# A change to a kernel

A Trainium2 kernel in Tile for eight cores. Each change is traced through the code before it is run; then its result is given, and at the end why.

## The inputs

From the reference program:

~~~python
D_MODEL = 1024
BATCH = 1
SEQ = 512
DEPTH = 1
CHUNK = 64
NORM_EPS = 1e-6
N_HEADS_A = 4
HEAD_DIM_A = 128
KEY_DIM_A = N_HEADS_A * HEAD_DIM_A
VAL_DIM_A = N_HEADS_A * HEAD_DIM_A
CONV_WIDTH = 4
CONV_DIM = 2 * KEY_DIM_A + VAL_DIM_A
N_Q_HEADS_B = 8
N_KV_HEADS_B = 2
GQA_GROUP = N_Q_HEADS_B // N_KV_HEADS_B
HEAD_DIM_B = 64
Q_DIM_B = N_Q_HEADS_B * HEAD_DIM_B
KV_DIM_B = N_KV_HEADS_B * HEAD_DIM_B
WINDOW = 128
WINDOW_CHUNKS = WINDOW // CHUNK
IN_PROJ_WIDTHS = (CONV_DIM, VAL_DIM_A, N_HEADS_A, N_HEADS_A, Q_DIM_B, KV_DIM_B, KV_DIM_B, D_MODEL, D_MODEL)
IN_PROJ_DIM = sum(IN_PROJ_WIDTHS)
N_EXPERT_GROUPS = 4
EXPERTS_PER_GROUP = 4
N_EXPERTS = N_EXPERT_GROUPS * EXPERTS_PER_GROUP
TOP_K_IN_GROUP = 2
D_FF_EXPERT = 256
kernel_name = "hybrid_deltanet_swa_hmoe_block"
_drawn_inputs = setup_float32
def setup_float32(seed: int = 0) -> dict:
    key = jax.random.key(0)
    ks = jax.random.split(key, 20)
    f32 = jnp.float32
    L = DEPTH
    def dense(k, shape, fan_in):
        return jax.random.normal(k, shape, f32) * fan_in ** -0.5
    def gain(k, shape):
        return 1.0 + 0.02 * jax.random.normal(k, shape, f32)
    dt = jnp.exp(jax.random.uniform(ks[5], (L, N_HEADS_A), f32, jnp.log(1e-3), jnp.log(1e-1)))
    return {
        "x": jax.random.normal(ks[0], (BATCH, SEQ, D_MODEL), f32),
        "norm_mix_w": gain(ks[1], (L, D_MODEL)),
        "w_in": dense(ks[2], (L, D_MODEL, IN_PROJ_DIM), D_MODEL),
        "conv_w": dense(ks[3], (L, CONV_WIDTH, CONV_DIM), CONV_WIDTH),
        "a_log": jnp.log(jax.random.uniform(ks[4], (L, N_HEADS_A), f32, 1.0, 16.0)),
        "dt_bias": dt + jnp.log(-jnp.expm1(-dt)),
        "delta_norm_w": gain(ks[6], (L, HEAD_DIM_A)),
        "sinks": 0.5 * jax.random.normal(ks[7], (L, N_Q_HEADS_B), f32),
        "w_out_a": dense(ks[8], (L, VAL_DIM_A, D_MODEL), VAL_DIM_A),
        "w_out_b": dense(ks[9], (L, Q_DIM_B, D_MODEL), Q_DIM_B),
        "w_out": dense(ks[10], (L, D_MODEL, D_MODEL), D_MODEL),
        "norm_ffn_w": gain(ks[11], (L, D_MODEL)),
        "w_router_group": dense(ks[12], (L, D_MODEL, N_EXPERT_GROUPS), D_MODEL),
        "b_router_group": 0.01 * jax.random.normal(ks[13], (L, N_EXPERT_GROUPS), f32),
        "w_router_expert": dense(ks[14], (L, D_MODEL, N_EXPERTS), D_MODEL),
        "b_router_expert": 0.01 * jax.random.normal(ks[15], (L, N_EXPERTS), f32),
        "w_gate": dense(ks[16], (L, N_EXPERTS, D_MODEL, D_FF_EXPERT), D_MODEL),
        "w_up": dense(ks[17], (L, N_EXPERTS, D_MODEL, D_FF_EXPERT), D_MODEL),
        "w_down": dense(ks[18], (L, N_EXPERTS, D_FF_EXPERT, D_MODEL), D_FF_EXPERT),
        "norm_final_w": gain(ks[19], (D_MODEL,)),
    }
def setup_float32(seed=0):
    import zlib
    import numpy as np
    out = dict(_drawn_inputs(seed))
    spreads = {}
    factors = {'norm_mix_w': 2.678,
     'delta_norm_w': 12.297,
     'sinks': 64.0,
     'b_router_group': 54.081,
     'b_router_expert': 38.696,
     'norm_final_w': 8.067,
     'norm_ffn_w': 8.0}
    for name, (base, spread) in spreads.items():
        noise = np.random.default_rng([zlib.crc32(name.encode()), seed]).standard_normal(out[name].shape)
        drawn = base * np.exp(spread * noise) if base else spread * noise
        out[name] = __import__('jax').numpy.asarray(drawn.astype(out[name].dtype))
    for name, factor in factors.items():
        out[name] = (out[name] * factor).astype(out[name].dtype)
    return out
def setup_inputs():
    return {k: jnp.asarray(v).astype(jnp.bfloat16) for k, v in setup_float32(0).items()}
~~~

## The kernel

This version passes the check below. Parts that the changes do not touch are left out, as marked.

~~~python
from concourse import mybir
import concourse.bass as bass
import numpy as np
import ml_dtypes
from concourse.libnrt import get_dma_mask_from_physical, logical_to_physical_core_id
f32 = mybir.dt.float32
f16 = mybir.dt.float16
bf = mybir.dt.bfloat16
A = mybir.AluOpType
AF = mybir.ActivationFunctionType
AX = mybir.AxisListType
NEG = -1e30
CAP = 32
def input_shard_spec():
    r8 = ("core_a", "core_b", "hbm")
    return {
        "a_log": (None, ("core_a", "core_b")),
        "dt_bias": (None, ("core_a", "core_b")),
        "sinks": (None, r8),
        "w_gate": (None, r8, None, None),
        "w_up": (None, r8, None, None),
        "w_down": (None, r8, None, None),
    }
def _consts():
# ... lines 25 to 41 left out
    return np.concatenate([ident, tri, same, strict, b8.T, b8, strict & ~near, ind, i[:, None] >= CAP, np.tile(np.arange(64)[None, :] + 1, (128, 1)), dm, dm0], axis=1).astype(ml_dtypes.bfloat16)
def kernel(tc, ins, outs):
    nc = tc.nc
    V, S, G, T, Y = nc.vector, nc.scalar, nc.gpsimd, nc.tensor, nc.sync
# ... lines 46 to 51 left out
        name="percore")
    cb_d = nc.inline_tensor(cb_np, name="cbf16")
    w_in = ins["w_in"].rearrange("o (k p) c -> p (o k) c", p=128)
    with tc.sbuf_pool(name="sb", bufs=1) as pool, tc.sbuf_pool(name="tmp", bufs=3) as tmp:
        cnt = [0]
        pp = [tc.psum_pool(name="ps", bufs=8), {"c": 4, "f": 4}]
        pp.append(pp[0].__enter__())
        cur = [None]
        SHARE = {"g16": "xs0", "PT": "xs2", "zg": "wv", "sg2": "xs1", "qx": "xs2", "AT": "xs2x", "X": "wk", "kd": "sg1", "sg0": "wv", "wu": "xs3", "st": "wnb", "NT": "M", "N": "MT", "N2": "M2", "N2T": "M2T",
                 "Yy": "F", "F2": "Q", "zs": "eU"}
        PERSIST = set("rG rB rO rX0 rX1 nfr rC rY0 rY1 rY2 rY3 rF0 rF1 cb cf wob woa wo nw wr br wgu wdn onesb eps id16 xo ob4 yb16 wrf brf".split())
        def sb(shape, dt, name=None):
            cnt[0] += 1
            if name is None:
                nb = int(np.prod(shape[1:])) * (4 if dt == f32 else 2)
                return tmp.tile(shape, dt, name=f"t{cnt[0]}", tag=f"tmp{nb}", bufs=4 if nb == 2048 else 3)
            if name in PERSIST:
                return pool.tile(shape, dt, name=name)
            return cur[0].tile(shape, dt, name=name, tag=SHARE.get(name, name))
        def behind(a, b):
            tc.add_manual_dep(a.ins, b.ins.name, mybir.DependencyInfo(mybir.DependencyClass.NoSync, mybir.DependencyReason.DATA), reason="issue order")
        def ps(dt=f32, tag="c"):
            cnt[0] += 1
            n = 512 if dt == f32 else 1024
            return pp[2].tile([128, n], dt, name=f"p{cnt[0]}", tag=f"bank_{tag}", bufs=pp[1][tag])
        rG = sb([128, 8, 128], f16, "rG")
        rB = sb([128, 8, 64], f16, "rB")
        rO = sb([128, 8, 64], f16, "rO")
        rX = [sb([128, 8, 8 * c], f16, f"rX{i}") for i, c in enumerate((CAP, 64 - CAP))]
        rC = sb([64, 8, 2], f16, "rC")
        rY = [sb([128, 1024], bf, f"rY{i}") for i in range(4)]
        rF = [sb([64, 8, 512], bf, f"rF{i}") for i in range(2)]
        wz0 = pool.tile([128, 512], bf, name="wz0")
        V.memset(wz0[:], 0.0)
        for t in rF:
            (G if t is rF[0] else V).memset(t[:].bitcast(f32), 0.0)
        S.preload_act_table_set("natural_log_exp_and_others")
        with tc.collective(replica_groups=[list(range(8))],
                           shared_outs=[t[:] for t in (rG, rB, rO, rC, *rX, *rY, *rF)], sems=12) as cc:
            p1 = tc.sbuf_pool(name="p1", bufs=1)
            cur[0] = p1.__enter__()
            cb = sb([128, 1347], bf, "cb")
            xs = [sb([128, 1024], bf, f"xs{t}") for t in range(4)]
            for t in range(4):
                Y.dma_start(out=xs[t][:], in_=ins["x"].rearrange("o (t p) d -> p (o t) d", p=128)[:, t, :])
                if t == 0:
                    Y.dma_start(out=cb[:, 0:128], in_=cb_d[:, 0:128])
                    wnr = sb([1, 1024], bf, "wnr")
                    Y.dma_start(out=wnr[:], in_=ins["norm_mix_w"][:, :])
            wk = sb([128, 8, 128], bf, "wk")
            Y.dma_start(out=wk[:], in_=w_in[:, :, bass.ds(hd * 128 + 512, 128)])
            wav = sb([128, 8, 66], bf, "wav")
            with nc.allow_non_contiguous_dma(reason="small") if hasattr(nc, "allow_non_contiguous_dma") else _null():
                Y.dma_start(out=wav[:, :, 0:1], in_=w_in[:, :, bass.ds(hd + 2048, 1)])
                Y.dma_start(out=wav[:, :, 1:2], in_=w_in[:, :, bass.ds(hd + 2052, 1)])
            Y.dma_start(out=wav[:, :, 2:66], in_=w_in[:, :, bass.ds(kvg * 64 + 2696, 64)])
            cw = sb([128, 3, 4], bf, "cw")
            for n, off in ((1, 512), (2, 1024), (0, 0)):
                Y.dma_start(out=cw[:, n, :], in_=ins["conv_w"].rearrange("o j c -> c (o j)")[bass.ds(hd * 128 + off, 128), :])
            sc = sb([128, 3], bf, "sc")
            for n, nm in enumerate(("a_log", "dt_bias", "sinks")):
                Y.dma_start(out=sc[:, n:n + 1], in_=ins[nm][:, :].to_broadcast([128, 1]))
            Y.dma_start(out=cb[:, 128:898], in_=cb_d[:, 128:898])
            wv = sb([128, 8, 128], bf, "wv")
            Y.dma_start(out=wv[:], in_=w_in[:, :, bass.ds(hd * 128 + 1024, 128)])
            wqk = sb([128, 8, 128], bf, "wqk")
            Y.dma_start(out=wqk[:, :, 0:64], in_=w_in[:, :, bass.ds(pid * 64 + 2056, 64)])
            Y.dma_start(out=wqk[:, :, 64:128], in_=w_in[:, :, bass.ds(kvg * 64 + 2568, 64)])
            pcs = sb([128, 3], f32, "pcs")
            Y.dma_start(out=pcs[:], in_=r_slope[bass.ds(pid, 1), :].to_broadcast([128, 3]))
            wq = sb([128, 8, 128], bf, "wq")
            Y.dma_start(out=wq[:], in_=w_in[:, :, bass.ds(hd * 128, 128)])
            Y.dma_start(out=cb[:, 898:1347], in_=cb_d[:, 898:1347])
            wg = sb([128, 8, 256], bf, "wg")
            Y.dma_start(out=wg[:], in_=w_in[:, :, bass.ds(pid * 256 + 2824, 256)])
            wz = sb([128, 8, 128], bf, "wz")
            Y.dma_start(out=wz[:], in_=w_in[:, :, bass.ds(hd * 128 + 1536, 128)])
            dnw = sb([128, 1], bf, "dnw")
            Y.dma_start(out=dnw[:], in_=ins["delta_norm_w"].rearrange("o d -> d o"))
# ... lines 131 to 138 left out
            G.memset(xo[64:128, :], 0.0)
            Y.dma_start(out=xo[0:64, :], in_=ins["x"].rearrange("o t d -> (o t) d")[bass.ds(pid * 64, 64), :])
            nw = sb([128, 2, 8], bf, "nw")
            Y.dma_start(out=nw[:, 0, :], in_=ins["norm_ffn_w"].rearrange("o (k p) -> p (o k)", p=128))
            Y.dma_start(out=nw[:, 1, :], in_=ins["norm_final_w"].rearrange("(k p) -> p k", p=128))
            nfr = sb([64, 1024], bf, "nfr")
            Y.dma_start(out=nfr[:], in_=ins["norm_final_w"].rearrange("(o d) -> o d", o=1)[:, :].to_broadcast([64, 1024]))
            wr = sb([128, 8, 20], bf, "wr")
            Y.dma_start(out=wr[:, :, 0:4], in_=ins["w_router_group"].rearrange("o (k p) c -> p (o k) c", p=128))
            Y.dma_start(out=wr[:, :, 4:20], in_=ins["w_router_expert"].rearrange("o (k p) c -> p (o k) c", p=128))
            br = sb([64, 20], bf, "br")
            Y.dma_start(out=br[:, 0:4], in_=ins["b_router_group"][:, :].to_broadcast([64, 4]))
            Y.dma_start(out=br[:, 4:20], in_=ins["b_router_expert"][:, :].to_broadcast([64, 16]))
            for t in range(8):
                Y.dma_start(out=wo[:, t, :], in_=ins["w_out"].rearrange("o (k p) c -> p (o k) c", p=128)[:, t, :])
# ... lines 154 to 166 left out
            dmb, dm0b = cb[:, 963:1155], cb[:, 1155:1347]
            onesb = sb([128, 128], bf, "onesb")
            G.memset(onesb[:], 1.0)
            eps = sb([128, 1], f32, "eps")
            G.memset(eps[:], 1e-6)
            epq = sb([128, 1], f32, "epq")
            G.memset(epq[:], 1.28e-10)
            nones = sb([128, 128], bf, "nones")
            G.memset(nones[:], -1.0)
            id16 = sb([128, 128], f16, "id16")
            V.tensor_copy(out=id16[:], in_=idb)
            hx = [sb([128, 515], f16, f"hx{n}") for n in range(3)]
            for n in range(3):
                G.memset(hx[n][:, 0:3], 0.0)
            kbp = sb([128, 64 + 512], f16, "kbp")
            G.memset(kbp[:], 0.0)
            qbT = sb([128, 512], f16, "qbT")
            G.memset(qbT[64:128, :], 0.0)
            P = sb([128, 4, 256], f16, "P")
            G.memset(P[:, :, 0:64], 0.0)
            hT = sb([128, 8, 512], f16, "hT")
            ssq = sb([128, 4], f32, "ssq")
            rsd = sb([128, 4], f32, "rsd")
            rsB = sb([128, 512], f16, "rsB")
            pw = ps()
            for _ in range(7):
                T.matmul(pw[:], wz0[:, 0:128], wz0[:], start=True, stop=True)
            pw = ps()
            for k in range(8):
                T.matmul(pw[:, k:k + 1], wnr[0:1, k * 128:k * 128 + 128], onesb[0:1, 0:1], start=True, stop=True)
            wnc = sb([128, 8], f32, "wnc")
            V.tensor_scalar(out=wnc[:], in0=pw[:, 0:8], scalar1=1.0 / 16, scalar2=None, op0=A.mult)
            eps16 = sb([128, 1], f32, "eps16")
            V.memset(eps16[:], 1e-6 / 256)
            def square(t):
                junk = sb([128, 1024], f16)
                if t in (0, 2):
                    return S.activation(junk[:], xs[t][:], AF.Square, accum_out=ssq[:, t:t + 1])
                else:
                    return V.scalar_tensor_tensor(out=junk[:], in0=xs[t][:], scalar=1.0, in1=xs[t][:], op0=A.mult, op1=A.mult, accum_out=ssq[:, t:t + 1])
            def transp(h):
                pk = [ps(tag="cf"[h]) for _ in range(4)]
                for i in range(2):
                    t = 2 * h + i
                    for k in range(8):
                        T.matmul(pk[k // 2][:, (k % 2) * 256 + i * 128:(k % 2) * 256 + i * 128 + 128], xs[t][:, k * 128:k * 128 + 128], idb, start=True, stop=True)
                return pk
            def evac(h, pk):
                for j in range(4):
                    dst, src = hT[:, 2 * j:2 * j + 2, h * 256:h * 256 + 256], pk[j][:].rearrange("p (k c) -> p k c", k=2)
                    if j % 2 == 0:
                        v_ = V.tensor_tensor(out=dst, in0=src, in1=wnc[:, 2 * j:2 * j + 2].unsqueeze(2).to_broadcast([128, 2, 256]), op=A.mult)
                    else:
                        for k in range(2):
                            s_ = S.mul(dst[:, k, :], src[:, k, :], wnc[:, 2 * j + k:2 * j + k + 1])
                return v_, s_
            def rms(h):
                sl = slice(2 * h, 2 * h + 2)
                S.activation(rsd[:, sl], ssq[:, sl], AF.Ln, bias=eps16[:], scale=1.0 / (1024 * 256))
                S.activation(rsd[:, sl], rsd[:, sl], AF.Exp, scale=-0.5)
                D = sb([128, 2, 128], f16, f"Dd{h}")
                for i in range(2):
                    V.tensor_scalar(out=D[:, i, :], in0=id16[:], scalar1=rsd[:, 2 * h + i:2 * h + i + 1], scalar2=None, op0=A.mult)
                p = ps(tag="f")
                T.matmul(p[:, 0:256], onesb[:], D[:].rearrange("p i c -> p (i c)"), start=True, stop=True)
                V.tensor_copy(out=rsB[:, h * 256:h * 256 + 256], in_=p[:, 0:256])
            square(0)
            square(1)
            square(2)
            square(3)
            pk0 = transp(0)
            evac(0, pk0)
            rms(0)
            pk1 = transp(1)
            evac(1, pk1)
            rms(1)
            sinkf = sb([128, 1], f32, "sinkf")
            V.tensor_copy(out=sinkf[:], in_=sc[:, 2:3])
            dtf = sb([128, 1], f32, "dtf")
            V.tensor_copy(out=dtf[:], in_=sc[:, 1:2])
            nea = sb([128, 1], f32, "nea")
            S.activation(nea[:], sc[:, 0:1], AF.Exp)
            V.tensor_scalar(out=nea[:], in0=nea[:], scalar1=-1.0, scalar2=None, op0=A.mult)
            dnf = sb([128, 1], f32, "dnf")
            dg = sb([128, 12, 128], f16, "dg")
            for n in (1, 2, 0):
                for j in range(4):
                    (V if n == 1 and j % 2 == 0 else G).tensor_scalar(out=dg[:, n * 4 + j, :], in0=id16[:], scalar1=cw[:, n, j:j + 1], scalar2=None, op0=A.mult)
            slI = sb([128, 128], bf, "slI")
            G.tensor_scalar(out=slI[:], in0=idb, scalar1=pcs[:, 0:1], scalar2=None, op0=A.mult)
            f2 = "p t c -> p (t c)"
            def hk(k):
                return hT[:, k, :]
            def htok(t, k):
                return hT[:, k, t * 128:t * 128 + 128]
            def proj(w, tag):
                p = ps(tag=tag)
                for k in range(8):
                    T.matmul(p[:], w(k), hk(k), start=(k == 0), stop=(k == 7))
                return p
            def sigm(src, out):
                e = sb([128, 512], f32)
                S.activation(e[:], src, AF.Exp, scale=-1.0)
                S.activation(e[:], e[:], AF.Ln, bias=1.0)
                S.activation(out, e[:], AF.Exp, scale=-1.0)
            R = {}
            def conv(n, w, tag):
                p = proj(w, tag)
                V.tensor_tensor(out=hx[n][:, 3:515], in0=p[:], in1=rsB[:], op=A.mult)
                yield
                p2 = ps(tag=tag)
# ... lines 278 to 285 left out
            def bcol(c):
                return c.unsqueeze(2).to_broadcast([128, 4, 128])
            def expo(l, tag):
                p = ps(tag=tag)
                for n in range(2):
                    T.matmul(p[:], l, R["DT"][n][:].rearrange(f2), start=(n == 0), stop=(n == 1))
                return p
            def hilo(x, nm):
                n = x.shape[1]
                o = sb([128, 2 * n], f16, nm)
                V.tensor_copy(out=o[:, 0:n], in_=x)
                V.tensor_tensor(out=o[:, n:2 * n], in0=x, in1=o[:, 0:n], op=A.subtract)
                return o
            def bc(m):
                return m.unsqueeze(1).to_broadcast([128, 4, 128])
            def mat(nm):
                return sb([128, 4, 128], f16, nm)
            def th_ab():
                pab = ps(tag="f")
                for t in range(4):
                    for k in range(8):
                        T.matmul(pab[:, 66 * t:66 * t + 66], htok(t, k), wav[:, k, :], start=(k == 0), stop=(k == 7))
                pabv = pab[:, 0:264].rearrange("p (t c) -> p c t", c=66)
                yab = sb([128, 8], f32, "yab")
                V.scalar_tensor_tensor(out=yab[:, 0:4], in0=pabv[:, 0, :], scalar=-1.0, in1=rsd[:], op0=A.mult, op1=A.mult)
                V.tensor_tensor(out=yab[:, 4:8], in0=pabv[:, 1, :], in1=rsd[:], op=A.mult)
                V.tensor_scalar(out=yab[:, 4:8], in0=yab[:, 4:8], scalar1=dtf[:, 0:1], scalar2=None, op0=A.add)
                vbs = sb([128, 4, 64], f16, "vbs")
                R["vb"] = vbs
                aab = sb([128, 8], f32, "aab")
                V.scalar_tensor_tensor(out=aab[:], in0=yab[:], scalar=-1.0, in1=yab[:], op0=A.mult, op1=A.min)
                S.activation(aab[:], aab[:], AF.Exp)
                S.activation(aab[:], aab[:], AF.Ln, bias=1.0)
                spl = sb([128, 8], f32, "spl")
                V.scalar_tensor_tensor(out=spl[:], in0=yab[:], scalar=0.0, in1=aab[:], op0=A.max, op1=A.add)
                gl = sb([128, 4], f32, "gl")
                V.tensor_scalar(out=gl[:], in0=spl[:, 4:8], scalar1=nea[:, 0:1], scalar2=None, op0=A.mult)
                gs = hilo(gl[:], "gs")
                DT = [mat("DG0"), mat("DG1")]
                for t in range(4):
                    for n in range(2):
                        V.tensor_scalar(out=DT[n][:, t, :], in0=tri, scalar1=gs[:, 4 * n + t:4 * n + t + 1], scalar2=None, op0=A.mult)
                R["DT"] = DT
# ... lines 329 to 332 left out
                for n in range(2):
# ... lines 334 to 337 left out
                    for i in range(2):
                        t = 2 * n + i
                        S.activation(eL[:, t * 128:t * 128 + 128], pL[:, i * 128:i * 128 + 128], AF.Exp, bias=nsp[:, t:t + 1])
                R["eL"] = eL
                yield
                V.tensor_tensor(out=vbs[:], in0=pab[:, 0:264].rearrange("p (t c) -> p t c", c=66)[:, :, 2:66], in1=rsd[:].unsqueeze(2).to_broadcast([128, 4, 64]), op=A.mult)
                gi = sb([128, 8, 2], f16, "gi")
                V.tensor_tensor(out=gi[:], in0=gs[:].unsqueeze(2).to_broadcast([128, 8, 2]), in1=ind.unsqueeze(1).to_broadcast([128, 8, 2]), op=A.mult)
                pG = ps(tag="f")
                for n, (l, r, w) in enumerate(((tri, gs, 4), (blk, gs, 4), (onesb[:], gi, 8))):
                    rv = r[:] if w == 4 else r[:].rearrange("p a b -> p (a b)")
                    for h in range(2):
# ... lines 350 to 356 left out
                V.tensor_tensor(out=ex[:, 8:12], in0=cs[:, 4:8], in1=cs[:, 0:4], op=A.subtract)
                S.activation(ex[:, 0:4], spl[:, 0:4], AF.Exp, scale=-1.0)
                S.activation(ex[:, 4:8], cc_[:], AF.Exp)
                S.activation(ex[:, 8:12], ex[:, 8:12], AF.Exp)
                V.tensor_scalar(out=ex[:, 4:8], in0=ex[:, 4:8], scalar1=-1.0, scalar2=None, op0=A.mult)
                for e in range(2):
                    V.tensor_tensor(out=ex[:, 12 + 4 * e:16 + 4 * e], in0=ex[:, 8:12], in1=ind[:, e:e + 1].to_broadcast([128, 4]), op=A.mult)
                cd = sb([128, 8], f32, "cd")
                S.activation(cd[:], cs[:, 8:16], AF.Exp)
                R["ab"] = (ex, cd)
                yield
# ... lines 368 to 371 left out
            def th_k(h):
                tk = slice(h * 256, h * 256 + 256)
                ts = (2 * h, 2 * h + 1)
                def half(nm):
                    if nm not in hm_:
                        hm_[nm] = mat(nm)
                    return hm_[nm]
                def bc2(m):
                    return m.unsqueeze(1).to_broadcast([128, 2, 128])
                def mm(*terms):
                    p = ps()
                    for i, t in enumerate(ts):
                        for n, (l, r) in enumerate(terms):
                            lt = id16[:] if l is None else l[:, t, :]
                            rt = id16[:] if r is None else r[:, t, :]
                            T.matmul(p[:, i * 128:i * 128 + 128], lt, rt, start=(n == 0), stop=(n == len(terms) - 1))
                    return p
                def ev(p, nm, eng, plus=None):
                    m = half(nm)
                    dst = m[:, 2 * h:2 * h + 2, :].rearrange(f2)
                    if plus is not None:
                        V.tensor_tensor(out=dst, in0=p[:, 0:256], in1=plus[:, 2 * h:2 * h + 2, :].rearrange(f2), op=A.add)
                    elif eng == "v":
                        V.tensor_copy(out=dst, in_=p[:, 0:256])
                    else:
                        S.copy(dst, p[:, 0:256])
                    return m
                p = ps()
                for k in range(8):
                    T.matmul(p[:, 0:256], wk[:, k, :], hT[:, k, tk], start=(k == 0), stop=(k == 7))
                V.tensor_tensor(out=hx[1][:, 3 + h * 256:259 + h * 256], in0=p[:, 0:256], in1=rsB[:, tk], op=A.mult)
                yield
                p2 = ps()
                for j in range(4):
                    T.matmul(p2[:, 0:256], dg[:, 4 + j, :], hx[1][:, h * 256 + j:h * 256 + j + 256], start=(j == 0), stop=(j == 3))
                e = sb([128, 256], f32)
                S.activation(e[:], p2[:, 0:256], AF.Exp, scale=-1.0)
                S.activation(e[:], e[:], AF.Ln, bias=1.0)
                S.activation(e[:], e[:], AF.Exp, scale=-1.0)
                kr = sb([128, 256], f16)
                V.tensor_tensor(out=kr[:], in0=p2[:, 0:256], in1=e[:], op=A.mult)
                yield
                sq = sb([128, 256], bf)
                V.tensor_tensor(out=sq[:], in0=kr[:], in1=kr[:], op=A.mult)
                p = ps()
                T.matmul(p[:, 0:256], onesb[:], sq[:], start=True, stop=True)
                r = sb([128, 256], f32)
                S.activation(r[:], p[:, 0:256], AF.Ln, bias=eps[:])
                rr = sb([128, 256], f16)
                S.activation(rr[:], r[:], AF.Exp, scale=-0.5)
                V.tensor_tensor(out=kT[:, tk], in0=kr[:], in1=rr[:], op=A.mult)
                yield
                pkk = ps()
                for i, t in enumerate(ts):
                    T.matmul(pkk[:, i * 128:i * 128 + 128], kT[:, t * 128:t * 128 + 128], kT[:, t * 128:t * 128 + 128], start=True, stop=True)
                L16 = half("L16")
                Lh = L16[:, 2 * h:2 * h + 2, :]
                V.scalar_tensor_tensor(out=Lh.rearrange(f2), in0=pkk[:, 0:256], scalar=-1.0, in1=R["eL"][:, tk], op0=A.mult, op1=A.mult)
                ptr = ps(f16)
                for i, t in enumerate(ts):
                    T.transpose(ptr[:, i * 128:i * 128 + 128], L16[:, t, :], id16[:])
                M, MT, Lo, IM = half("M"), half("MT"), half("Lo"), half("IM")
                hs_ = slice(2 * h, 2 * h + 2)
                V.tensor_tensor(out=M[:, hs_, :], in0=Lh, in1=bc2(b8), op=A.mult)
                V.tensor_tensor(out=MT[:, hs_, :], in0=ptr[:, 0:256].rearrange("p (t c) -> p t c", t=2), in1=bc2(b8t), op=A.mult)
                G.tensor_tensor(out=IM[:, hs_, :], in0=M[:, hs_, :], in1=bc2(id16[:]), op=A.add)
                G.tensor_tensor(out=Lo[:, hs_, :], in0=Lh, in1=bc2(b8n), op=A.mult)
                yield
                M2 = ev(mm((MT, M)), "M2", "s")
                M2T = ev(mm((M, MT)), "M2T", "v")
                yield
                F = ev(mm((M2, M2T), (None, None)), "F", "s")
                Q = ev(mm((M2T, IM)), "Q", "v", IM)
                yield
                S8 = ev(mm((Q, F)), "S8", "v")
                T8 = ev(mm((F, Q)), "T8", "s")
                yield
                NT = ev(mm((Lo, S8)), "NT", "s")
                N = ev(mm((S8, Lo)), "N", "v")
                yield
                N2 = ev(mm((NT, N)), "N2", "s")
                N2T = ev(mm((N, NT)), "N2T", "s")
                Yy = ev(mm((NT, T8)), "Yy", "v", T8)
                yield
                F2 = ev(mm((N2, N2T), (None, None)), "F2", "s")
                Q8 = ev(mm((N2T, Yy)), "Q8", "v", Yy)
                yield
                hm_["S64"] = R["S64"]
                ev(mm((Q8, F2)), "S64", "vs"[h])
                yield
            def th_v():
# ... lines 463 to 465 left out
                X = sb([128, 4, 256], f16, "X")
                kd = sb([128, 4, 2, 128], f16, "kd")
                ptk = ps(f16, "f")
                for t in range(4):
                    T.transpose(ptk[:, t * 128:t * 128 + 128], kT[:, t * 128:t * 128 + 128], id16[:])
                ptkv = ptk[:, 0:512].rearrange("p (t c) -> p t c", t=4)
                V.tensor_tensor(out=X[:, :, 0:128], in0=ptkv, in1=ex[:, 4:8].unsqueeze(2).to_broadcast([128, 4, 128]), op=A.mult)
# ... lines 473 to 508 left out
            def th_z():
                V.tensor_copy(out=dnf[:], in_=dnw[:])
                zs = sb([128, 512], f32, "zs")
                zt = R["fill"][0]
                sigm(zt[:], zs[:])
                zg = sb([128, 512], f32, "zg")
                V.scalar_tensor_tensor(out=zg[:], in0=zt[:], scalar=dnf[:, 0:1], in1=zs[:], op0=A.mult, op1=A.mult)
                R["zg"] = zg
                yield
            def th_b():
# ... lines 519 to 552 left out
                PT = sb([128, 8, 128], f16, "PT")
# ... lines 554 to 584 left out
            def th_d():
# ... lines 586 to 596 left out
                AT = sb([128, 4, 2, 128], f16, "AT")
# ... lines 598 to 609 left out
                def fill():
                    for w in (lambda k: wz[:, k, :], lambda k: wg[:, k, 128:256]):
                        p = ps(tag="f")
                        for k in range(8):
                            yield T.matmul(p[:], w(k), hk(k), start=(k == 0), stop=(k == 7))
                        raw = sb([128, 512], f16, f"raw{len(R['fill'])}")
                        S.copy(raw[:], p[:])
                        o = sb([128, 512], f16, f"fill{len(R['fill'])}")
                        G.tensor_tensor(out=o[:], in0=raw[:], in1=rsB[:], op=A.mult)
                        R["fill"].append(o)
                fl_ = fill()
                for c in range(7):
                    t, e = c // 2, c % 2
                    sl = pse[e][:, t * 128:t * 128 + 128]
                    m = T.matmul(sl, kd[:, t, e, :], wu[:, t, 128:256], start=True, stop=(c == 0))
                    if c == 0:
                        V.tensor_copy(out=st[:, 1, :], in_=sl)
                    else:
                        m = T.matmul(sl, AT[:, t, e, :], st[:, c, :], start=False, stop=True)
                        behind(m, last)
                        V.scalar_tensor_tensor(out=st[:, c + 1, :], in0=st[:, c, :], scalar=cd[:, c:c + 1], in1=sl, op0=A.mult, op1=A.add)
                    last = m
                    for _ in range(3):
                        f_ = next(fl_, None)
                        if f_ is not None:
                            behind(f_, last)
                            last = f_
                for _ in fl_:
                    pass
                pRT = ps()
                for t in range(4):
                    T.matmul(pRT[:, t * 128:t * 128 + 128], wu[:, t, 0:128], qk[:, t, :], start=True, stop=True)
                RT = sb([128, 512], f16, "RT")
                V.tensor_tensor(out=RT[:], in0=qd[:], in1=pRT[:], op=A.add)
                oa = sb([128, 512], f16, "oa")
                pO = [ps(), ps()]
                yield
                for n in range(2):
                    tk = slice(n * 256, n * 256 + 256)
                    for i in range(2):
                        t = 2 * n + i
                        T.matmul(pO[n][:, i * 128:i * 128 + 128], wu[:, t, 128:256], qk[:, t, :], start=True, stop=False)
                        for e in range(2):
                            c = 2 * t + e
                            if c:
                                T.matmul(pO[n][:, (c % 4) * 64:(c % 4) * 64 + 64], st[:, c, :], RT[:, c * 64:c * 64 + 64], start=False, stop=(e == 1))
                    so = sb([128, 256], bf)
                    S.activation(so[:], pO[n][:, 0:256], AF.Square)
                    pn = ps()
                    T.matmul(pn[:, 0:256], onesb[:], R["sqq"][:, tk], start=True, stop=False)
                    T.matmul(pn[:, 0:256], onesb[:], so[:], start=False, stop=True)
                    og = sb([128, 256], f32)
                    V.tensor_tensor(out=og[:], in0=pO[n][:, 0:256], in1=R["zg"][:, tk], op=A.mult)
                    rs = sb([128, 256], f32)
                    S.activation(rs[:], pn[:, 0:256], AF.Ln, bias=epq[:], scale=1.0 / 128)
                    S.activation(rs[:], rs[:], AF.Exp, scale=-0.5)
                    V.tensor_tensor(out=oa[:, tk], in0=og[:], in1=rs[:], op=A.mult)
                    yield
                inc = cc.remote_dma_broadcast_einops(rO[:], oa[:], remote_sem=cc.sems[2], rearrange="R p (S c) -> S p R c")
                cc.wait_inc(cc.sems[2], inc, acquire=[rO[:]])
                yield
            def th_y():
                rBv = rB[:].rearrange("p (h e) c -> p h e c", e=2)
                ob4 = sb([128, 4, 64], f16, "ob4")
                G.tensor_tensor(out=ob4[:], in0=rBv[:, :, 0, :], in1=rBv[:, :, 1, :], op=A.add)
                pyb = ps(tag="f")
                for d in range(8):
                    for h in range(4):
                        T.matmul(pyb[:, d * 64:d * 64 + 64], wob[:, h, d * 128:d * 128 + 128], ob4[:, h, :], start=(h == 0), stop=(h == 3))
                yb = sb([128, 512], f16, "yb16")
                V.tensor_tensor(out=yb[:].rearrange("p (d c) -> p d c", d=8), in0=pyb[:].rearrange("p (d c) -> p d c", d=8), in1=rGv[:, 8:16, :], op=A.mult)
                R["yb"] = yb
                wrf = sb([128, 8, 20], f32, "wrf")
                G.tensor_copy(out=wrf[:], in_=wr[:])
                brf = sb([64, 20], f32, "brf")
                G.tensor_copy(out=brf[:], in_=br[:])
                R["wrf"], R["brf"] = wrf, brf
                yield
            rGv = rG[:].rearrange("p r (j c) -> p (r j) c", j=2)
            th = {n: f() for n, f in (("k", lambda: th_k(0)), ("l", lambda: th_k(1)), ("a", th_ab), ("v", th_v), ("q", th_q), ("z", th_z), ("b", th_b), ("g", th_g), ("d", th_d), ("y", th_y))}
            for n in "a a k l k l k l a a k l k l k l k l k l k l k l k l v b v v v g g q b q b q q q b b b d z d g g y d d".split():
                next(th[n], None)
            p1.__exit__(None, None, None)
            pp[0].__exit__(None, None, None)
            pp[0] = tc.psum_pool(name="ps2", bufs=8, reuse_waits="tile")
            pp[1:] = [{"c": 3, "f": 3, "a0": 1, "a1": 1}, pp[0].__enter__()]
            p2 = tc.sbuf_pool(name="p2", bufs=1, reuse_waits="tile")
            cur[0] = p2.__enter__()
            yb = R["yb"]
            mT = sb([128, 512], f16, "mT")
            for n in range(2):
                pya = ps(tag="cf"[n])
                for d in range(4):
                    for h in range(4):
                        T.matmul(pya[:, d * 64:d * 64 + 64], woa[:, h, (4 * n + d) * 128:(4 * n + d) * 128 + 128], rO[:, 2 * h, :], start=(h == 0), stop=(h == 3))
                ya = sb([128, 256], f16)
                sl = slice(n * 256, n * 256 + 256)
                V.tensor_tensor(out=ya[:].rearrange("p (d c) -> p d c", d=4), in0=pya[:, 0:256].rearrange("p (d c) -> p d c", d=4), in1=rGv[:, 4 * n:4 * n + 4, :], op=A.mult)
                V.tensor_tensor(out=mT[:, sl], in0=ya[:], in1=yb[:, sl], op=A.add)
            d8 = "p (d c) -> p d c"
            sq = sb([128, 512], bf, "sq")
            xw = sb([128, 8, 64], f32, "xw")
            xh = sb([128, 8, 64], f16, "xh")
            for n in range(2):
                px = ps(tag="cf"[n])
                for i in range(4):
                    d = 4 * n + i
                    T.matmul(px[:, i * 64:i * 64 + 64], xo[:, d * 128:d * 128 + 128], idb[:, 0:64], start=True, stop=False)
                    for k in range(8):
                        T.matmul(px[:, i * 64:i * 64 + 64], wo[:, k, d * 128:d * 128 + 128], mT[:, k * 64:k * 64 + 64], start=False, stop=(k == 7))
                def s1():
                    S.activation(sq[:, n * 256:n * 256 + 256], px[:, 0:256], AF.Square)
                def v1():
                    V.tensor_tensor(out=xw[:, 4 * n:4 * n + 4, :], in0=px[:, 0:256].rearrange(d8, d=4), in1=nw[:, 0, 4 * n:4 * n + 4].unsqueeze(2).to_broadcast([128, 4, 64]), op=A.mult)
                    V.tensor_copy(out=xh[:, 4 * n:4 * n + 4, :], in_=xw[:, 4 * n:4 * n + 4, :])
                s1()
                v1()
            plg = ps(tag="f")
            for d in range(8):
                T.matmul(plg[0:64, 32:33], sq[:, d * 64:d * 64 + 64], onesb[:, 0:1], start=(d == 0), stop=(d == 7))
            for d in range(8):
                T.matmul(plg[0:64, 0:20], xw[:, d, :], R["wrf"][:, d, :], start=(d == 0), stop=(d == 7))
            rt = sb([64, 16], f32, "rt")
            pwm = ps(tag="a0")
            for _ in range(8):
                T.matmul(pwm[:], mT[:, 0:128], sq[:], start=True, stop=True)
            S.activation(rt[:, 8:9], plg[0:64, 32:33], AF.Ln, bias=eps[0:64, :], scale=1.0 / 1024)
            S.activation(rt[:, 8:9], rt[:, 8:9], AF.Exp, scale=-0.5)
            ptk = ps(f16)
            for d in range(8):
                T.transpose(ptk[0:64, d * 128:d * 128 + 128], xh[:, d, :], id16[:])
            xk = sb([64, 1024], f16, "xk")
            S.mul(xk[:, 0:512], ptk[0:64, 0:512], rt[:, 8:9])
            lg = sb([64, 20], f32, "lg")
            V.scalar_tensor_tensor(out=lg[:], in0=plg[0:64, 0:20], scalar=rt[:, 8:9], in1=R["brf"][:], op0=A.mult, op1=A.add)
            V.tensor_reduce(out=rt[:, 0:1], in_=lg[:, 0:4], axis=AX.X, op=A.max)
            mask = sb([64, 4], bf, "mask")
            V.tensor_scalar(out=mask[:], in0=lg[:, 0:4], scalar1=rt[:, 0:1], scalar2=None, op0=A.is_equal)
            S.mul(xk[:, 512:1024], ptk[0:64, 512:1024], rt[:, 8:9])
            ppos = ps(tag="f")
            T.matmul(ppos[0:64, 0:4], tri[0:64, 0:64], mask[:], start=True, stop=True)
            posm = sb([64, 4], f32, "posm")
            V.tensor_tensor(out=posm[:], in0=ppos[0:64, 0:4], in1=mask[:], op=A.mult)
            oha = sb([64, 4, 64], f16, "oha")
            V.tensor_tensor(out=oha[:], in0=iota[0:64, :].unsqueeze(1).to_broadcast([64, 4, 64]), in1=posm[:].unsqueeze(2).to_broadcast([64, 4, 64]), op=A.is_equal)
            hs = [sb([128, 4, 2, 8, CAP], f16, "hs0"), sb([128, 4, 2, 8, 64 - CAP], f16, "hs1")]
            def dispatch(b):
                c = hs[b].shape[4]
                o = 0 if b == 0 else CAP
                for n in range(2):
                    p = ps(tag="cf"[n])
                    for k in range(4):
                        mm = T.matmul(p[:, k * 4 * c:k * 4 * c + 4 * c].rearrange("p (g c) -> p g c", g=4), xk[:, (4 * n + k) * 128:(4 * n + k) * 128 + 128], oha[:, :, o:o + c], start=True, stop=True)
                    src = p[:, 0:16 * c].rearrange("p (k g c) -> p g k c", k=4, g=4)
                    dst = hs[b][:, :, 0, 4 * n:4 * n + 4, :]
# ... lines 765 to 799 left out
            NT_ = 4
            SL = 16
# ... lines 802 to 810 left out
            def bank(i):
                return fb["ps"][i] if fb else ps(tag="cf"[i])
            def scratch(n_, dt, nm):
                if not fb:
                    return sb([128, n_], dt)
                if nm not in fb:
                    fb[nm] = sb([128, n_], dt, "fb_" + nm)
                return fb[nm]
            def cbt(b, c):
                r0 = b * CAP
                t_ = sb([128, 2, 8, c], f16, f"cb{b}")
                for e in range(2):
                    p = bank(e)
                    for r_ in range(8):
                        T.matmul(p[:, r_ * c:r_ * c + c], rC[r0:r0 + c, r_, e:e + 1].to_broadcast([c, 128]), id16[r0:r0 + c, r0:r0 + c], start=True, stop=True)
                    V.tensor_copy(out=t_[:, e, :, :].rearrange("p r c -> p (r c)"), in_=p[:, 0:8 * c])
                return t_
# ... lines 828 to 869 left out
            def ret(t):
                inc = cc.remote_dma_broadcast_einops(rY[t][:], yo[t][:], remote_sem=cc.sems[6 + t], rearrange="R (S p) c -> S (R p) c")
                cc.wait_inc(cc.sems[6 + t], inc, acquire=[rY[t][:]])
# ... lines 873 to 879 left out
            W = sb([128, NT_, 64], bf, "W")
# ... lines 881 to 887 left out
            ET = mybir.EngineType
            rv = nc.values_load(fl[0:1, 0:1], engines=(ET.PE, ET.DVE, ET.Activation), min_val=0, max_val=1)
            with tc.If(rv):
                fb["ps"] = [ps(tag="c"), ps(tag="f")]
# ... lines 892 to 937 left out
    def __enter__(self):
        return self
    def __exit__(self, *a):
        return False
~~~

## The check

Each version is built for the chip and then run in the instruction-level simulator with its race detector on. The run must end, and the outputs must be finite and agree with the reference within bounds. A version can fail by a data race, a semaphore race, a deadlock, NaN or inf, wrong values, a read of memory that it has not written, or a refusal by the build. The simulator fills memory that was never written with NaN and refuses most reads of bytes that still belong to an earlier tile. Tile gives a tile its slot at its first write; tiles of one tag take their slots in the order in which the code first writes them, while other ready work may be reordered; a deadlock over slots is found when the kernel is built.

## Change 1, to the kernel above

~~~diff
--- before.py
+++ after.py
@@ -70,6 +70,9 @@
             return cur[0].tile(shape, dt, name=name, tag=SHARE.get(name, name))
         def behind(a, b):
             tc.add_manual_dep(a.ins, b.ins.name, mybir.DependencyInfo(mybir.DependencyClass.NoSync, mybir.DependencyReason.DATA), reason="issue order")
+        def chain(*i):
+            for a, b in zip(i, i[1:]):
+                behind(b, a)
         def ps(dt=f32, tag="c"):
             cnt[0] += 1
             n = 512 if dt == f32 else 1024
@@ -200,6 +203,8 @@
             V.memset(eps16[:], 1e-6 / 256)
             def square(t):
                 junk = sb([128, 1024], f16)
+                if t == 3:
+                    return G.scalar_tensor_tensor(out=junk[:], in0=xs[t][:], scalar=1.0, in1=xs[t][:], op0=A.mult, op1=A.mult, accum_out=ssq[:, t:t + 1])
                 if t in (0, 2):
                     return S.activation(junk[:], xs[t][:], AF.Square, accum_out=ssq[:, t:t + 1])
                 else:
@@ -212,34 +217,34 @@
                         T.matmul(pk[k // 2][:, (k % 2) * 256 + i * 128:(k % 2) * 256 + i * 128 + 128], xs[t][:, k * 128:k * 128 + 128], idb, start=True, stop=True)
                 return pk
             def evac(h, pk):
+                v_, s_ = [], []
                 for j in range(4):
                     dst, src = hT[:, 2 * j:2 * j + 2, h * 256:h * 256 + 256], pk[j][:].rearrange("p (k c) -> p k c", k=2)
                     if j % 2 == 0:
-                        v_ = V.tensor_tensor(out=dst, in0=src, in1=wnc[:, 2 * j:2 * j + 2].unsqueeze(2).to_broadcast([128, 2, 256]), op=A.mult)
+                        v_.append(V.tensor_tensor(out=dst, in0=src, in1=wnc[:, 2 * j:2 * j + 2].unsqueeze(2).to_broadcast([128, 2, 256]), op=A.mult))
                     else:
                         for k in range(2):
-                            s_ = S.mul(dst[:, k, :], src[:, k, :], wnc[:, 2 * j + k:2 * j + k + 1])
+                            s_.append(S.mul(dst[:, k, :], src[:, k, :], wnc[:, 2 * j + k:2 * j + k + 1]))
                 return v_, s_
             def rms(h):
                 sl = slice(2 * h, 2 * h + 2)
-                S.activation(rsd[:, sl], ssq[:, sl], AF.Ln, bias=eps16[:], scale=1.0 / (1024 * 256))
-                S.activation(rsd[:, sl], rsd[:, sl], AF.Exp, scale=-0.5)
+                a1 = S.activation(rsd[:, sl], ssq[:, sl], AF.Ln, bias=eps16[:], scale=1.0 / (1024 * 256))
+                a2 = S.activation(rsd[:, sl], rsd[:, sl], AF.Exp, scale=-0.5)
                 D = sb([128, 2, 128], f16, f"Dd{h}")
-                for i in range(2):
-                    V.tensor_scalar(out=D[:, i, :], in0=id16[:], scalar1=rsd[:, 2 * h + i:2 * h + i + 1], scalar2=None, op0=A.mult)
+                ds = [V.tensor_scalar(out=D[:, i, :], in0=id16[:], scalar1=rsd[:, 2 * h + i:2 * h + i + 1], scalar2=None, op0=A.mult) for i in range(2)]
                 p = ps(tag="f")
-                T.matmul(p[:, 0:256], onesb[:], D[:].rearrange("p i c -> p (i c)"), start=True, stop=True)
-                V.tensor_copy(out=rsB[:, h * 256:h * 256 + 256], in_=p[:, 0:256])
-            square(0)
-            square(1)
-            square(2)
-            square(3)
+                mm = T.matmul(p[:, 0:256], onesb[:], D[:].rearrange("p i c -> p (i c)"), start=True, stop=True)
+                return (a1, a2), ds, mm, V.tensor_copy(out=rsB[:, h * 256:h * 256 + 256], in_=p[:, 0:256])
+            sq_ = [square(t) for t in range(4)]
             pk0 = transp(0)
-            evac(0, pk0)
-            rms(0)
+            ev0 = evac(0, pk0)
+            rm0 = rms(0)
             pk1 = transp(1)
-            evac(1, pk1)
-            rms(1)
+            ev1 = evac(1, pk1)
+            rm1 = rms(1)
+            chain(sq_[0], sq_[2], *ev0[1], *rm0[0], *ev1[1], *rm1[0])
+            chain(sq_[1], *ev0[0], *rm0[1], ev1[0][0], rm0[3], ev1[0][1], *rm1[1], rm1[3])
+            pe = {"r0": [rm0[2]], "r1": [rm1[2]]}
             sinkf = sb([128, 1], f32, "sinkf")
             V.tensor_copy(out=sinkf[:], in_=sc[:, 2:3])
             dtf = sb([128, 1], f32, "dtf")
@@ -304,7 +309,7 @@
                 pab = ps(tag="f")
                 for t in range(4):
                     for k in range(8):
-                        T.matmul(pab[:, 66 * t:66 * t + 66], htok(t, k), wav[:, k, :], start=(k == 0), stop=(k == 7))
+                        pe.setdefault("a", []).append(T.matmul(pab[:, 66 * t:66 * t + 66], htok(t, k), wav[:, k, :], start=(k == 0), stop=(k == 7)))
                 pabv = pab[:, 0:264].rearrange("p (t c) -> p c t", c=66)
                 yab = sb([128, 8], f32, "yab")
                 V.scalar_tensor_tensor(out=yab[:, 0:4], in0=pabv[:, 0, :], scalar=-1.0, in1=rsd[:], op0=A.mult, op1=A.mult)
@@ -398,7 +403,7 @@
                     return m
                 p = ps()
                 for k in range(8):
-                    T.matmul(p[:, 0:256], wk[:, k, :], hT[:, k, tk], start=(k == 0), stop=(k == 7))
+                    pe.setdefault(h, []).append(T.matmul(p[:, 0:256], wk[:, k, :], hT[:, k, tk], start=(k == 0), stop=(k == 7)))
                 V.tensor_tensor(out=hx[1][:, 3 + h * 256:259 + h * 256], in0=p[:, 0:256], in1=rsB[:, tk], op=A.mult)
                 yield
                 p2 = ps()
@@ -687,8 +692,11 @@
                 yield
             rGv = rG[:].rearrange("p r (j c) -> p (r j) c", j=2)
             th = {n: f() for n, f in (("k", lambda: th_k(0)), ("l", lambda: th_k(1)), ("a", th_ab), ("v", th_v), ("q", th_q), ("z", th_z), ("b", th_b), ("g", th_g), ("d", th_d), ("y", th_y))}
-            for n in "a a k l k l k l a a k l k l k l k l k l k l k l k l v b v v v g g q b q b q q q b b b d z d g g y d d".split():
+            for n in "a k l a k l k l a a k l k l k l k l k l k l k l k l v b v b v g b v b g q q q q q d b z b g d g y d d".split():
                 next(th[n], None)
+                if "a" in pe and 0 in pe and 1 in pe:
+                    chain(*pe[0], *pe["r0"], *pe["a"], *pe[1], *pe["r1"])
+                    pe.clear()
             p1.__exit__(None, None, None)
             pp[0].__exit__(None, None, None)
             pp[0] = tc.psum_pool(name="ps2", bufs=8, reuse_waits="tile")
~~~

### Trace

Step 1. The hunks, in order.
- `chain(*i)`: calls `behind(b, a)` on neighbours, so it only adds ordering edges.
- `square`: `t == 3` moves from V to G. It writes `junk` (tag tmp2048) and `ssq[:, 3:4]`.
- `evac`: `v_` and `s_` become lists with two and four entries. The operands are the same.
- `rms`: the same six instructions, now returned. `p` is still `ps(tag="f")`.
- Two chains follow over the S and V instructions. `pe` starts with the two `rms` matmuls as `r0` and `r1`.
- `th_ab`: its 32 matmuls into `pab` (`ps(tag="f")`) are collected in `pe["a"]`.
- `th_k(h)`: its 8 projection matmuls into `p` (`ps()`, tag c) are collected in `pe[0]` and `pe[1]`.
- The thread order string changes, and a PE chain is added: `chain(*pe[0], *pe["r0"], *pe["a"], *pe[1], *pe["r1"])`.

Step 2. Which way does an edge point? `behind(m, last)` in the printed `th_d` loop is called with `last` the earlier matmul and `m` the later one, so the first argument is issued after the second. `chain` calls `behind(b, a)`, so each element comes after the one before it. The PE chain therefore demands pe[0], then `rm0[2]`, then pe["a"], then pe[1], then `rm1[2]`.

Step 3. Square on G. Does GpSimd touch PSUM here? `xs[3]`, `junk` and `ssq` are all `sb` tiles in SBUF, so the PSUM ban is not touched. Whether the builder takes `accum_out` on this engine is not shown, and the Trainium skill does not say. This stays as a small open risk. The reader of `ssq[:, 3:4]` is the `Ln` of `rms(1)` over `ssq[:, 2:4]`, a tile access that is tracked. The four junk tiles fill the four slots of tmp2048, as before.

Step 4. The S chain: sq0, sq2, four `S.mul` of half 0, `Ln`/`Exp` of `rms(0)`, four `S.mul` of half 1, `Ln`/`Exp` of `rms(1)`. Does any element need a later one? `rms(0)` reads `ssq[:, 0:2]`, from sq0 (S) and sq1 (V). The `S.mul` of half 0 need pk0 and `wnc`. No element needs a later S instruction by data.

Step 5. The V chain: sq1, two evacuations of half 0, two D writes of `rms(0)`, `ev1[0][0]`, the copy `rm0[3]`, `ev1[0][1]`, two D writes of `rms(1)`, `rm1[3]`. Can `rm0[3]` behind `ev1[0][0]` block? Tag f has four slots. The first writes in code order are the `rms(0)` p, pk1[0], pk1[1], pk1[2], pk1[3]. The fifth, pk1[3], needs a released slot.

`ev1[0][0]` reads pk1[0], written by the k = 0, 1 matmuls for both i = 0 and i = 1. Those i = 1 matmuls stand after the first write of pk1[3] (i = 0, k = 6) in code. They write an already placed tile, so they are ready work and may go ahead. `ev1[0][0]` then runs, frees pk1[0], and pk1[3] gets a slot. This is tight, but it has a way through.

Step 6. The tag c tiles: pw, pw, pk0[0..3], then the p of `th_k(0)`, and so on. The second pw is freed by `wnc`. pk0[2] and pk0[3] use the two pw slots, and the p of `th_k(0)` waits for a pk0 bank, freed by evacuation 0. pe[0] needs `hT[:, k, 0:256]` and `wk`, neither of which depends on `rm0[2]`. So placing `rm0[2]` after pe[0] is possible, and pk1 (tag f, after the `rms(0)` p) then follows.

Step 7. Now the tail of the PE chain against tag f. Is the order of first writes on tag f compatible with pe["a"] before `rm1[2]`? In code `rm1 = rms(1)` runs before any thread is started, and inside it:
`p = ps(tag="f")` and `mm = T.matmul(p[:, 0:256], onesb[:], D[:]...)`.
That matmul is `rm1[2]`, and it is the first write of this p. Only later does `next(th["a"])` reach `pab = ps(tag="f")`, whose first write is `pe["a"][0]`.

The sequence of first writes on tag f:
1. `rms(0)` p (by `rm0[2]`)
2. to 5. pk1[0..3]
6. `rms(1)` p (by `rm1[2]`)
7. pab (by `pe["a"][0]`)

Tiles of one tag are first written in code order, so number 7 cannot take its slot before number 6. Hence `pe["a"][0]` comes after `rm1[2]`.

The chain says the reverse. `rm1[2]` is behind pe[1][7], which is behind ... pe[1][0], which is behind pe["a"][31], which is behind ... pe["a"][0]. The cycle is `rm1[2]` -> pe[1] -> pe["a"] -> slot order of `bank_f` -> `rm1[2]`. Free banks do not help: the order itself closes the cycle, even with pk1[0] released.

Step 8. Is the chain really made? `pe["a"]` is filled in the first segment of `th_ab`, pe[0] in the first of k, pe[1] in the first of l. The string begins `a k l`, so after `l` the condition `"a" in pe and 0 in pe and 1 in pe` holds and the chain is added once; `pe.clear()` stops repeats. Could the first a-segment end before the matmuls? They follow directly after `pab = ps(tag="f")` at the start of the generator, with no yield between. In the passing version no such edge existed, so `rm1[2]` could go first. The chain with r0 has no like conflict: pe[0] is on tag c.

Step 9. The moved threads, briefly. Counts are equal before and after: a 4, v 4, b 6, g 4, q 5, d 4, z 1, y 1. `y` still follows all six b, and z follows the first d, which has `R["fill"]` as before. All q come before the first d. The shared tags of `PT` (xs2) and `sg0` (wv) have first writes in partly omitted bodies (th_b, th_q), so their new order cannot be fully followed here. `eL` is needed in the fourth k segment, after the third and fourth a.

Step 10. Weighing. Steps 4 to 6 hold a tight but passable order. The `accum_out` on G and the shared tags remain unresolved. Step 7 is a cycle on every schedule, between the added edge that puts `rm1[2]` last and the first-write order of `bank_f`, and it is found as the slots are assigned in the build. The forecast is a deadlock at build; a refusal of the GpSimd instruction when it is traced is the lesser alternative.

Verdict before the run: it deadlocks (chance of passing: 12 in 100).

### Result

The version was refused by the build.

~~~text
ValueError: I-272: Engine Pool is invalid for TensorScalarPtr instruction. Must be DVE. A scalar_tensor_tensor runs only on the Vector engine (DVE), and the compiler refuses the program. Use nc.vector.scalar_tensor_tensor
~~~

## Trying a fix

The message says that `scalar_tensor_tensor`, a TensorScalarPtr instruction, was given to engine Pool and runs only on DVE. The change set this off in `square`: for `t == 3` it returns `G.scalar_tensor_tensor`. Every other printed `scalar_tensor_tensor` is on `V`. Pool has to multiply with `tensor_tensor`, used on `G` elsewhere, and DVE has to sum the products into `ssq[:, 3:4]`; this keeps the multiplication on Pool. A second conflict is the one of step 7. On `bank_f`, `rm1[2]` writes its tile before `pe["a"][0]` writes `pab`, in code order, yet the chain puts `rm1[2]` last. Moving `pe["r1"]` in front of `pe["a"]` agrees with that order and keeps the rest of the chain.

~~~diff
--- before.py
+++ after.py
@@ -205,5 +205,6 @@
                 junk = sb([128, 1024], f16)
                 if t == 3:
-                    return G.scalar_tensor_tensor(out=junk[:], in0=xs[t][:], scalar=1.0, in1=xs[t][:], op0=A.mult, op1=A.mult, accum_out=ssq[:, t:t + 1])
+                    G.tensor_tensor(out=junk[:], in0=xs[t][:], in1=xs[t][:], op=A.mult)
+                    return V.tensor_reduce(out=ssq[:, t:t + 1], in_=junk[:], axis=AX.X, op=A.add)
                 if t in (0, 2):
                     return S.activation(junk[:], xs[t][:], AF.Square, accum_out=ssq[:, t:t + 1])
@@ -696,5 +697,5 @@
                 next(th[n], None)
                 if "a" in pe and 0 in pe and 1 in pe:
-                    chain(*pe[0], *pe["r0"], *pe["a"], *pe[1], *pe["r1"])
+                    chain(*pe[0], *pe["r0"], *pe["r1"], *pe["a"], *pe[1])
                     pe.clear()
             p1.__exit__(None, None, None)
~~~

No Pool instruction of the refused kind remains, and the matmul chain now follows the first writes on `bank_f`. The products are rounded to float16 before their sum, a small error over 1024 terms. The junk tiles still number four for four slots. Two risks stay: `rm0[3]` held behind `ev1[0][0]` while `pk1[3]` wants a fifth tile of tag f, and the new thread order over shared tags in left-out bodies. Passing is somewhat likelier than failing. Chance of passing: 60 in 100.

The patched version passed the check.

The patched version passed in the simulator and was not run on a chip. The patch cures the refusal: Pool multiplies and DVE sums. It gives up the single fused instruction, the unrounded products and the place of `rm1[2]` at the end of the chain. The V chain held behind `ev1[0][0]` and the new thread order passed with it. The chain hunk was not tested alone, so the cycle of step 7 is not proven by a run.

## Why change 1 failed

The deciding rule comes from the build's own text: the operation is tied to one engine, whatever its operands. `sq_ = [square(t) for t in range(4)]` reaches `t == 3` on every build, so the refusal depends on no schedule, value or slot. Before the change the same operands went through the `else` branch on `V`, which protected them.

On a chip. The build refuses this version, so no program exists and nothing reaches a chip.

The trace in hindsight. Step 3 went wrong. It stood at the right line but asked only about PSUM and whether "the builder takes `accum_out` on this engine", taking for granted that Pool has the instruction at all. In the printed parts of the kernel before the change `G` gets only `memset`, `tensor_copy`, `tensor_scalar` and `tensor_tensor`. That pattern proves no rule, but it marked the call as unprecedented.

Step 10 then ranked the operand risk below the slot cycle. Even with both real, an instruction refused as it is traced comes first, since scheduling is done on leaving the Tile context; the message does not say at which point the refusal was raised.

The cycle of step 7 follows from the printed order and the rule for first writes of one tag, but no run reached it: the patched version removed both conflicts at once. The conclusion of step 5, that the V chain leaves a way through, holds, for the patched version keeps that chain and passed; the run does not show which tile of tag f was released first. The counts in steps 3 and 9 hold.

To carry over. When a change moves a `scalar_tensor_tensor` from the Vector engine to Pool, check first whether Pool accepts that instruction, before weighing its operands or any ordering; the build here accepts it only on the Vector engine.
